# A change to a kernel

A Trainium2 kernel in Tile for eight cores. Each change is traced through the code before it is run; then its result is given, and at the end why.

## The inputs

From the reference program:

~~~python
D_MODEL = 2048
BATCH = 1
SEQ = 256
DEPTH = 2
GRID_W = 64
HEAD_DIM = 128
NA_HEADS = 4
NA_WIN_ROWS = 8
NA_WIN_COLS = 16
MLA_HEADS = 6
MLA_Q_RANK = 512
MLA_KV_RANK = 256
MLA_NOPE = 128
MLA_ROPE = 64
MLA_V = 128
MLA_Q_BLOCK = 128
ROPE_THETA = 10000.0
SWA_HEADS = 6
SWA_KV_HEADS = 2
SWA_WINDOW = 128
SWA_BLOCK = 128
D_A = NA_HEADS * HEAD_DIM
D_B = MLA_HEADS * MLA_V
D_C = SWA_HEADS * HEAD_DIM
D_MIX = D_A + D_B + D_C
IN_A = 3 * D_A
IN_B = MLA_Q_RANK + MLA_KV_RANK + MLA_ROPE
IN_C = (SWA_HEADS + 2 * SWA_KV_HEADS) * HEAD_DIM
D_IN = IN_A + IN_B + IN_C
D_FF = -(-8 * D_MODEL // (3 * 256)) * 256
DEEPNORM_ALPHA = (2 * DEPTH) ** 0.25
DEEPNORM_BETA = (8 * DEPTH) ** -0.25
LN_EPS = 1e-5
RMS_EPS = 1e-6
NEG_INF = -1e30
kernel_name = "hybrid_parallel_heads_encoder"
~~~

The reference program's inputs, by name, type and shape, before any split over the cores:

~~~text
x: bfloat16 [1, 256, 2048]
c: bfloat16 [1, 2048]
w_ada: bfloat16 [2, 2048, 12288]
b_ada: bfloat16 [2, 12288]
w_in: bfloat16 [2, 2048, 3648]
na_rpb: bfloat16 [2, 4, 15, 31]
mla_q_norm: bfloat16 [2, 512]
mla_kv_norm: bfloat16 [2, 256]
mla_w_uq: bfloat16 [2, 512, 1152]
mla_w_ukv: bfloat16 [2, 256, 1536]
swa_sink: bfloat16 [2, 6]
out_norm_g: bfloat16 [2, 2048]
w_o: bfloat16 [2, 2048, 2048]
ln1_g: bfloat16 [2, 2048]
ln1_b: bfloat16 [2, 2048]
w_gu: bfloat16 [2, 2048, 11264]
w_down: bfloat16 [2, 5632, 2048]
ln2_g: bfloat16 [2, 2048]
ln2_b: bfloat16 [2, 2048]
~~~

## The kernel

This version passes the check below. Parts that the changes do not touch are left out, as marked.

~~~python
import ml_dtypes
import numpy as np
import concourse.bass as bass
from concourse import mybir
BF = mybir.dt.bfloat16
HF = mybir.dt.float16
F32 = mybir.dt.float32
ACT = mybir.ActivationFunctionType
ALU = mybir.AluOpType
AX = mybir.AxisListType
G8 = [list(range(8))]
D, S, L = 2048, 256, 2
FF = 5632
FFC = FF // 8
CIN = 456
ALPHA = float((2 * L) ** 0.25)
S128 = float(128 ** -0.5)
S192 = float(192 ** -0.5)
NEG = -1e30
NAQ, NAK, NAV = 0, 512, 1024
CQ, CKV, KR = 1536, 2048, 2304
SWQ, SWK, SWV = 2368, 3136, 3392
ADA_BUFS = 4
PCS = ((0, 5), (5, 10), (10, 14), (14, 16))
FBLK = (128, 128, 64, 128, 128, 128)
def input_shard_spec():
    return {"w_in": (None, None, ("core_a", "core_b", "hbm"))}
# ... lines 28 to 85 left out
    cc = np.zeros((128, 2), np.float32)
# ... lines 87 to 104 left out
def kernel(tc, ins, outs):
    nc = tc.nc
    C = {k: nc.inline_tensor(v, name=f"const_{k}") for k, v in _constants().items()}
    full = lambda t: t[tuple(slice(None) for _ in t.shape)]
    I = {k: full(v) for k, v in ins.items()}
# ... lines 110 to 119 left out
    ):
        V, A, PE, P = nc.vector, nc.scalar, nc.tensor, nc.gpsimd
        def mm_ps():
            return pmm.tile([128, 512], F32, name="mm", tag="mm")
        def tp_ps(dt=HF):
            return ptp.tile([128, 1024], dt, name="tp", tag="tp")
        def st_ps():
            return pst.tile([128, 512], F32, name="st", tag="st")
        def warm(n):
            ps = mm_ps()
            for _ in range(n):
                PE.matmul(ps[:], lhsT=identb[:], rhs=wsrc[:], start=True, stop=True)
        ident = cst.tile([128, 128], HF, name="ident")
        ones = cst.tile([128, 1], F32, name="ones")
        cbf = cst.tile([128, 2, 256], F32, name="cbf")
        rq = cst.tile([64, 2, 32], F32, name="rq")
        wsrc = cst.tile([128, 512], BF, name="wsrc")
        nc.vector.memset(wsrc[:], 0.0)
        chain = []
        DEPTH = 3
        pend = []
        gate = []
        def dep(inst, on):
            tc.add_manual_dep(
                inst.ins, on.ins.name,
                mybir.DependencyInfo(mybir.DependencyClass.Sync, mybir.DependencyReason.DATA),
                reason="throttle",
            )
        def wload(dst, src):
            inst = nc.sync.dma_start(out=dst, in_=src)
            if len(chain) >= DEPTH:
                dep(inst, chain[-DEPTH])
            if gate:
                dep(inst, gate.pop())
            chain.append(inst)
            return inst
        def pump(n, after=None):
            gate.clear()
            if after is not None:
                gate.append(after)
            for _ in range(n):
                if pend:
                    pend.pop(0)()
            gate.clear()
        def enq(r, alloc, *srcs):
            cell = []
            def one(f):
                def go():
                    if not cell:
                        cell.append(alloc())
                        r.append(cell[0])
                    dst, src = f(cell[0])
                    wload(dst, src)
                return go
            pend.extend(one(f) for f in srcs)
        def gather(dst, src, pat, kind="repeat"):
            with tc.collective(replica_groups=G8, shared_outs=[dst], sems=1) as cc:
                (recv,) = cc.sems
                inc = cc.remote_dma_broadcast_einops(dst, src, remote_sem=recv, **{kind: pat})
                cc.wait_inc(recv, inc, acquire=[dst])
        mhalf = cst.tile([128, 32], F32, name="mhalf")
        V.memset(mhalf[:], -0.5)
        def rsqrt_(ap):
            return P.tensor_tensor(out=ap, in0=ap, in1=mhalf[:, 0:ap.shape[1]], op=ALU.pow)
        def gather_u(uT, fill):
            with tc.collective(replica_groups=G8, shared_outs=[uT[:]], sems=2) as cc:
                incs = []
                for i in range(2):
                    src = fill(i)
                    incs.append(cc.remote_dma_broadcast_einops(
                        uT[:, 8 * i:8 * i + 8, :].rearrange("p a (r t) -> p a r t", r=8), src,
                        remote_sem=cc.sems[i], repeat="R p a t -> S p a R t"))
                for i in range(2):
                    cc.wait_inc(cc.sems[i], incs[i], acquire=[uT[:, 8 * i:8 * i + 8, :]])
        def cload(name, shape, dt, src=None):
            t = cst.tile(shape, dt, name=f"c_{name}")
            nc.sync.dma_start(out=t[:], in_=full(C[name]) if src is None else src)
            return t
        adav = I["w_ada"].rearrange("l (k p) f -> l p k f", p=128)
        def load_ada(l, v, tags=None):
            r = []
            for hh in range(2):
                def alloc(hh=hh):
                    if tags is None:
                        return wts.tile([128, 8, 256], BF, name="ada", tag="ada", bufs=ADA_BUFS)
                    return wts.tile([128, 8, 256], BF, name="ada_" + tags[hh], tag=tags[hh])
                enq(r, alloc, lambda w, hh=hh: (w[:], adav[l][:, 8 * hh:8 * hh + 8, bass.ds(pid * 256 + v * 2048, 256)]))
            return r
        rowsC = cst.tile([128, 128], BF, name="rowsC")
        rowsD = cst.tile([64, 128], BF, name="rowsD")
        rowsB = cst.tile([96, 2, 128], BF, name="rowsB")
        V.memset(rowsD[:], 0.0)
        identb = cload("identb", [128, 128], BF)
        V.memset(ones[:], 1.0)
        V.tensor_copy(out=ident[:], in_=identb[:])
        crow = cst.tile([16, 128], BF, name="crow")
        nc.sync.dma_start(out=crow[:], in_=I["c"].rearrange("o (k p) -> (o k) p", p=128))
        xin = [wts.tile([128, 2048], BF, name=f"xin{h}", tag=f"wgB{h}") for h in range(2)]
        xv = I["x"].rearrange("o (h p) d -> p (o h) d", p=128)
        wload(xin[0][:], xv[:, 0, :])
        pid = nc.partition_id()
        a0 = [load_ada(0, 0, ("wgA0", "wgA1")), load_ada(0, 1, ("wgA2", "wgA3"))]
        pump(4)
        nc.sync.dma_start(out=rowsB[:], in_=I["b_ada"].rearrange("l (k p) -> k l p", p=128))
        wload(xin[1][:], xv[:, 1, :])
        k32 = cload("k32", [128, 260], F32)
        ka = cload("ka", [128, 320], HF)
        perm = ka[0:64, 0:64]
        hs = ka[0:6, 64:320].rearrange("p (t m) -> p t m", t=2)
        rk = k32[:, 0:256].rearrange("p (a h c) -> p a h c", a=2, h=2)
        cc_, slp = k32[:, 256:258], k32[:, 258:260]
        xmine = wts.tile([32, 2048], BF, name="xmine", tag="wgB3")
        sinkT = cst.tile([6, 2], BF, name="sinkT")
        toep = cst.tile([128, L, 158], BF, name="toep")
        def small_params():
            nc.sync.dma_start(out=rowsD[0:32, :], in_=I["out_norm_g"].rearrange("l (k p) -> (l k) p", p=128))
            nc.sync.dma_start(out=rowsD[32:40, :], in_=I["mla_q_norm"].rearrange("l (k p) -> (l k) p", p=128))
            nc.sync.dma_start(out=rowsD[40:44, :], in_=I["mla_kv_norm"].rearrange("l (k p) -> (l k) p", p=128))
            for l in range(L):
                nc.sync.dma_start(out=rowsD[44 + 2 * l:46 + 2 * l, :], in_=I["b_ada"][l][bass.ds(pid * 256 + 4096, 256)].rearrange("(j p) -> j p", p=128))
            nc.sync.dma_start(out=sinkT[:], in_=I["swa_sink"].rearrange("l h -> h l"))
        def toep_params():
            for i, n in enumerate(("ln1_g", "ln1_b", "ln2_g", "ln2_b")):
                nc.sync.dma_start(out=rowsC[32 * i:32 * i + 32, :], in_=I[n].rearrange("l (k p) -> (l k) p", p=128))
            nc.sync.dma_start(out=kb[:], in_=full(C["kb"]))
            nc.sync.dma_start(out=xmine[:], in_=I["x"].rearrange("o s d -> (o s) d")[bass.ds(pid * 32, 32), :])
        def toep_load():
            rflat = I["na_rpb"].flatten()
            off = 7 * 31 + 15 - 31 - (pid // 2) * 31 - (pid % 2) * 32
            for h in range(4):
                b = rflat[bass.ds(off + h * 465, 2060)]
                nc.sync.dma_start(
                    out=toep[32 * h:32 * h + 32],
                    in_=bass.AP(tensor=b.tensor, offset=b.offset, ap=[[1, 32], [4 * 465, L], [1, 158]]),
                )
        def load_win(l):
            r = []
            src = I["w_in"][l].rearrange("(k p) f -> p k f", p=128)
            for i in range(4):
                enq(r, lambda i=i: wts.tile([128, 4, CIN], BF, name=f"win{i}"), lambda w, i=i: (w[:], src[:, 4 * i:4 * i + 4, :]))
            return r
        def load_mla(l):
            r = []
            s = I["mla_w_uq"][l].rearrange("(k p) f -> p k f", p=128)
            s2 = I["mla_w_ukv"][l].rearrange("(k p) f -> p k f", p=128)
            enq(r, lambda: wts.tile([128, 4, 1152], BF, name="wuq"), *[lambda w, i=i: (w[:, 2 * i:2 * i + 2], s[:, 2 * i:2 * i + 2]) for i in range(2)])
            enq(r, lambda: wts.tile([128, 2, 1536], BF, name="wukv"), *[lambda w, i=i: (w[:, i:i + 1], s2[:, i:i + 1]) for i in range(2)])
            return r
        def load_wo(l):
            r = []
            src = I["w_o"][l].rearrange("(k p) f -> p k f", p=128)
            for i in range(2):
                enq(r, lambda i=i: wts.tile([128, 8, 256], BF, name=f"wo{i}"), lambda w, i=i: (w[:], src[:, 8 * i:8 * i + 8, bass.ds(pid * 256, 256)]))
            return r
        def load_gu(l):
            src = I["w_gu"][l].rearrange("(k p) (g f) -> p k g f", p=128, g=2)
            r = []
            for nm_, o, n in (("wgA", 0, 320), ("wgB", 320, 384)):
                for q in range(4):
                    enq(r, lambda q=q, n=n, nm_=nm_: wts.tile([128, 2, 4, n], BF, name=f"{nm_}{q}", tag=f"{nm_}{q}"),
                        *[lambda w, i=i, q=q, o=o, n=n: (w[:, i], src[:, 4 * q:4 * q + 4, i, bass.ds(pid * FFC + o, n)]) for i in range(2)])
            return r
        def load_down(l):
            r = []
            o = 0
            for k, n in enumerate(FBLK):
                enq(r, lambda k=k: wts.tile([128, D], BF, name=f"wd{k}"), lambda w, o=o: (w[:], I["w_down"][l][bass.ds(pid * FFC + o, 128), :]))
                o += n
            return r
        pT = cst.tile([128, 192 + 128 + 64], F32, name="pT")
# ... lines 290 to 295 left out
        cT = cst.tile([128, 16], F32, name="cT")
        ps = tp_ps(BF)
        PE.transpose(ps[:, 0:16], crow[:], identb[0:16, 0:16])
        V.tensor_copy(out=cT[:], in_=ps[:, 0:16])
        cT = cT[:]
        th = cst.tile([128, 16], F32, name="th")
        cond = cst.tile([128, 16], BF, name="cond")
        A.activation(th[:], cT, ACT.Tanh, scale=0.5)
        A.preload_act_table_set("natural_log_exp_and_others")
        V.scalar_tensor_tensor(out=th[:], in0=th[:], scalar=1.0, in1=cT, op0=ALU.add, op1=ALU.mult)
        V.tensor_scalar_mul(cond[:], th[:], 0.5)
        mods = [cst.tile([128, 6, 16], F32, name=f"mod{l}") for l in range(L)]
        last = [None]
        def mod_steps(vs, tiles):
            n = len(vs)
            ps = st_ps()
            def step(i, j):
                for k in range(16):
                    PE.matmul(
                        ps[:, 2 * i + j:2 * i + j + 1], lhsT=tiles[i][k // 8][:, k % 8, j * 128:j * 128 + 128],
                        rhs=cond[:, k:k + 1], start=(k == 0), stop=(k == 15),
                    )
            def fin():
                mine = tmp.tile([128, 2 * n], F32, name=f"modm{n}")
                last[0] = V.tensor_copy(out=mine[:], in_=ps[:, 0:2 * n])
                return mine
            return [lambda i=i, j=j: step(i, j) for i in range(n) for j in range(2)], fin
        def mod_mm(vs, tiles):
            steps, fin = mod_steps(vs, tiles)
            for f in steps:
                f()
            return fin()
        def mod_fin(l, vs, allm):
            for i, v in enumerate(vs):
                V.tensor_tensor(
                    out=mods[l][:, v, :].rearrange("p (r j) -> p r j", j=2),
                    in0=allm[:, :, 2 * i:2 * i + 2], in1=bT[:, l, v, :].rearrange("p (r j) -> p r j", j=2), op=ALU.add,
                )
                if v in (1, 4):
                    V.tensor_scalar_add(mods[l][:, v, :], mods[l][:, v, :], 1.0)
                if v == 5:
                    V.tensor_scalar(out=mods[l][:, v, :], in0=mods[l][:, v, :], scalar1=1.0, scalar2=0.5, op0=ALU.add, op1=ALU.mult)
        def mod_part(l, vs, tiles):
            mine = mod_mm(vs, tiles)
            allm = tmp.tile([128, 8, 2 * len(vs)], F32, name=f"moda{len(vs)}")
            gather(allm[:], mine[:], "R p f -> S p R f")
            mod_fin(l, vs, allm)
        g1own = cst.tile([128, L, 2], F32, name="g1own")
        def mod_g1(l, mine):
            V.tensor_tensor(out=g1own[:, l, :], in0=mine, in1=ownbT[:, l, :], op=ALU.add)
            V.tensor_scalar_add(g1own[:, l, :], g1own[:, l, :], 1.0)
        def bc(ap, n):
            return ap.unsqueeze(2).to_broadcast([128, ap.shape[1], n])
        uT = act.tile([128, 16, 256], HF, name="uT", tag="uT")
        xT = act.tile([128, 16, 256], BF, name="xT", tag="proj")
        def x_half(h):
            for b0 in (0, 8):
                ps = tp_ps(BF)
                for b in range(8):
                    PE.transpose(ps[:, b * 128:b * 128 + 128], xin[h][:, (b0 + b) * 128:(b0 + b) * 128 + 128], identb[:])
                (V.tensor_copy if b0 == 0 else A.copy)(
                    out=xT[:, b0:b0 + 8, 128 * h:128 * h + 128], in_=ps[:].rearrange("p (b t) -> p b t", b=8))
        def u_half(h):
            for b in range(16):
                o_ = uT[:, b, 128 * h:128 * h + 128]
                i_ = xT[:, b, 128 * h:128 * h + 128]
                if b % 4 in (0, 2) or (h == 1 and b % 4 == 3):
                    V.tensor_scalar(out=o_, in0=i_, scalar1=mods[0][:, 1, b:b + 1], scalar2=mods[0][:, 0, b:b + 1], op0=ALU.mult, op1=ALU.add)
                elif b % 4 == 1:
                    A.activation(o_, i_, ACT.Identity, bias=mods[0][:, 0, b:b + 1], scale=mods[0][:, 1, b:b + 1])
                else:
                    P.tensor_scalar(out=o_, in0=i_, scalar1=mods[0][:, 1, b:b + 1], scalar2=mods[0][:, 0, b:b + 1], op0=ALU.mult, op1=ALU.add)
        x_half(0)
        mine0 = mod_mm([0, 1], a0)
        W = dict(win=load_win(0))
        pump(4, last[0])
        allm0 = tmp.tile([128, 8, 4], F32, name="moda2")
        gather(allm0[:], mine0[:], "R p f -> S p R f")
        ps = tp_ps(BF)
        PE.transpose(ps[:, 0:96], rowsB[:, 0, :], identb[0:96, 0:96])
        PE.transpose(ps[:, 96:192], rowsB[:, 1, :], identb[0:96, 0:96])
        V.tensor_copy(out=pT[:, 0:192], in_=ps[:, 0:192])
        warm(3)
        x_half(1)
        warm(2)
        pb = cst.tile([128, 960], BF, name="c_pb")
        wload(pb[:], full(C["pb"])[bass.ds(pid, 1)].rearrange("o p h -> p (o h)"))
        cb0 = pb[:, 0:256]
        sel = pb[:, 896:960].rearrange("p (h q) -> p h q", h=2)
        kb = cst.tile([128, 1024], HF, name="c_kb")
        rev = kb[:, 0:128]
        ysel = kb[:, 128:1024].rearrange("p (s m) -> p s m", s=7)
        W["mla"] = load_mla(0)
        pump(1)
        small_params()
        toep_load()
        W["wo"] = load_wo(0)
        a_rest = [load_ada(0, v, (f"wd{2 * i}", f"wd{2 * i + 1}")) for i, v in enumerate((2, 3, 4))]
        W["gu"] = load_gu(0)
        mod_fin(0, [0, 1], allm0)
        u_half(0)
        sinks = cst.tile([128, 2, L], F32, name="sinks")
        bias0 = cst.tile([128, L, 256], F32, name="bias0")
        kpeT = cst.tile([128, 256], HF, name="kpeT")
        qpeT = cst.tile([128, 6, 32], HF, name="qpeT")
        V.memset(kpeT[:], 0.0)
        V.memset(qpeT[:], 0.0)
        scl = cst.tile([128, 2], F32, name="scl")
        V.memset(scl[:, 1:2], S128)
        gep = cst.tile([128, 4], F32, name="gep")
        V.memset(gep[:, 0:1], 512e-6)
        V.memset(gep[:, 1:4], 768e-6)
        agT = cst.tile([128, 4, 2, 16], F32, name="agT")
        def late_setup():
            ps = tp_ps(BF)
            PE.transpose(ps[:, 0:64], rowsD[:], identb[0:64, 0:64])
            V.tensor_copy(out=pT[:, 320:384], in_=ps[:, 0:64])
            ps = st_ps()
            for t in range(2):
                PE.matmul(ps[:, 2 * t:2 * t + 2], lhsT=hs[:, t, :], rhs=sinkT[:], start=True, stop=True)
            V.tensor_copy(out=sinks[:], in_=ps[:, 0:4].rearrange("p (t l) -> p t l", l=L))
            V.tensor_scalar(out=sinks[:, 0, :], in0=sinks[:, 0, :], scalar1=cc_[:, 0:1], scalar2=-1.0, op0=ALU.add, op1=ALU.mult)
            V.tensor_scalar_mul(sinks[:, 1, :], sinks[:, 1, :], -1.0)
            V.tensor_scalar_mul(ogT[:, :, 0:4], ogT[:, :, 0:4], float(512 ** 0.5))
            V.tensor_scalar_mul(ogT[:, :, 4:16], ogT[:, :, 4:16], float(768 ** 0.5))
            for i in range(2):
                V.tensor_scalar_mul(cbf[:, i, :], pb[:, 256 + 256 * i:512 + 256 * i], slp[:, i:i + 1])
            V.tensor_tensor(out=rq[:].rearrange("p a q -> p (a q)"), in0=pb[0:64, 768:832], in1=pb[0:64, 832:896], op=ALU.add)
        def ln_setup():
            ps = tp_ps(BF)
            PE.transpose(ps[:, 0:128], rowsC[:], identb[:])
            V.tensor_copy(out=pT[:, 192:320], in_=ps[:, 0:128])
            V.tensor_scalar_mul(agT[:], lnT, ALPHA)
        def bias_setup():
            for l in range(L):
                for i in range(4):
                    V.scalar_tensor_tensor(out=bias0[:, l, 64 * i:64 * i + 64], in0=toep[:, l, 31 * i:31 * i + 64], scalar=-1.0 / S128, in1=cb0[:, 64 * i:64 * i + 64], op0=ALU.mult, op1=ALU.add)
        xres = act.tile([128, 16, 32], F32, name="xres", tag="xres", bufs=2)
        def own_x():
            ps = tp_ps(BF)
            for b in range(16):
                PE.transpose(ps[:, b * 32:b * 32 + 32], xmine[:, b * 128:b * 128 + 128], identb[0:32, 0:32])
            V.tensor_scalar_mul(xres[:].rearrange("p b t -> p (b t)"), ps[:, 0:512], ALPHA)
        lnlast = [None]
        LNEXP, TANH = "natural_log_exp_and_others", "exp_and_others"
        onesb = cst.tile([128, 128], BF, name="onesb")
        V.memset(onesb[:], 1.0)
        leps = cst.tile([128, 1], F32, name="leps")
        V.memset(leps[:], 1e-5)
        class LN:
            def __init__(self, l, which, want):
                self.r = tmp.tile([128, 16, 32], F32, name="lnr")
                self.rs = tmp.tile([128, 16, 2, 32], BF, name="lnsq")
                self.ps = st_ps()
                self.l, self.which, self.want = l, which, want
            def prep(self):
                g, b = lnT[:, 2 * self.which, self.l, :], lnT[:, 2 * self.which + 1, self.l, :]
                self.gsc, self.gsh = g, b
                if self.want is not None:
                    ml, vsc, vsh = self.want
                    gb = tmp.tile([128, 2, 16], F32, name="lngb")
                    V.tensor_tensor(out=gb[:, 0], in0=g, in1=mods[ml][:, vsc, :], op=ALU.mult)
                    V.tensor_tensor(out=gb[:, 1], in0=b, in1=mods[ml][:, vsc, :], op=ALU.mult)
                    V.tensor_tensor(out=gb[:, 1], in0=gb[:, 1], in1=mods[ml][:, vsh, :], op=ALU.add)
                    self.gsc, self.gsh = gb[:, 0], gb[:, 1]
            def piece(self, b0, b1, src):
                r = self.r[:, b0:b1]
                V.tensor_tensor(out=r, in0=src, in1=xres[:, b0:b1], op=ALU.add)
                A.activation(self.rs[:, b0:b1, 1, :], r, ACT.Square)
                V.tensor_copy(out=self.rs[:, b0:b1, 0, :], in_=r)
                for b in range(b0, b1):
                    PE.matmul(self.ps[:, 0:64], lhsT=onesb[:], rhs=self.rs[:, b].rearrange("p s t -> p (s t)"), start=(b == 0), stop=(b == 15))
            def stats(self):
                v = tmp.tile([128, 32], F32, name="lnv")
                self.rb = tmp.tile([128, 32], F32, name="lnrb")
                self.nm = tmp.tile([128, 32], F32, name="lnnm")
                A.activation(v[:], self.ps[:, 0:32], ACT.Square, scale=1.0 / D)
                V.tensor_scalar_mul(self.nm[:], self.ps[:, 0:32], -1.0 / D)
                V.scalar_tensor_tensor(out=v[:], in0=self.ps[:, 32:64], scalar=1.0 / D, in1=v[:], op0=ALU.mult, op1=ALU.subtract)
                A.activation(v[:], v[:], ACT.Ln, bias=leps[:])
                A.activation(self.rb[:], v[:], ACT.Exp, scale=-0.5)
                if self.want is not None:
                    warm(8)
            def out(self, dst, b0, b1):
                n = b1 - b0
                a = self.r[:, b0:b1]
                c = tmp.tile([128, 8, 32], F32, name="lnc")[:, 0:n]
                V.tensor_tensor(out=a, in0=a, in1=self.nm[:].unsqueeze(1).to_broadcast([128, n, 32]), op=ALU.add)
                V.tensor_tensor(out=c, in0=a, in1=bc(self.gsc[:, b0:b1], 32), op=ALU.mult)
                V.tensor_tensor(out=c, in0=c, in1=self.rb[:].unsqueeze(1).to_broadcast([128, n, 32]), op=ALU.mult)
                lnlast[0] = V.tensor_tensor(out=dst, in0=c, in1=bc(self.gsh[:, b0:b1], 32), op=ALU.add)
            def residual(self):
                x = act.tile([128, 16, 32], F32, name="xres", tag="xres", bufs=2)
                V.tensor_tensor(out=x[:], in0=self.r[:], in1=self.rb[:].unsqueeze(1).to_broadcast([128, 16, 32]), op=ALU.mult)
                V.tensor_tensor(out=x[:], in0=x[:], in1=bc(agT[:, 2 * self.which, self.l, :], 32), op=ALU.mult)
                V.tensor_tensor(out=x[:], in0=x[:], in1=bc(agT[:, 2 * self.which + 1, self.l, :], 32), op=ALU.add)
                return x
        def ln_gather(ln):
            u = tmp.tile([128, 16, 32], HF, name="lnu", tag="ckT")
            uT = act.tile([128, 16, 256], HF, name="uT", tag="uT")
            def fill(i):
                ln.out(u[:, 8 * i:8 * i + 8, :], 8 * i, 8 * i + 8)
                return u[:, 8 * i:8 * i + 8, :]
            gather_u(uT, fill)
            return uT, ln.residual()
        for l in range(L):
            mod = mods[l]
            pjm = act.tile([128, 2, CIN], HF, name="pjm", tag="pjm")
            proj = act.tile([128, 2, 8, CIN], HF, name="proj", tag="proj")
            pss = [None, None]
            def win_mm(h, k0, k1):
                if pss[h] is None:
                    pss[h] = mm_ps()
                for k in range(k0, k1):
                    PE.matmul(pss[h][:, 0:CIN], lhsT=uT[:, k, 128 * h:128 * h + 128], rhs=W["win"][k // 4][:, k % 4, :], start=(k == 0), stop=(k == 15))
            with tc.collective(replica_groups=G8, shared_outs=[proj[:]], sems=2) as cc:
                incs = []
                if l == 0:
                    u_half(1)
# ... lines 515 to 520 left out
                for h in range(2):
                    if l > 0:
                        win_mm(h, 0, 16)
                    ps = pss[h]
                    e1 = A.copy(out=pjm[:, h, :], in_=ps[:, 0:CIN])
                    incs.append(cc.remote_dma_broadcast_einops(proj[:, h], pjm[:, h], remote_sem=cc.sems[h], repeat="R p f -> S p R f"))
                for h in range(2):
                    cc.wait_inc(cc.sems[h], incs[h], acquire=[proj[:, h]])
            if l == 0:
                pump(3, e1)
                toep_params()
                pump(2 + 6)
            else:
                pump(10, e1)
            if l == 0:
                late_setup()
            prh = [proj[:, h].rearrange("p r f -> p (r f)") for h in range(2)]
            rst = tmp.tile([128, 2], F32, name="rst")
            ckn = tmp.tile([128, 2, 256], HF, name="ckn")
            kro = tmp.tile([128, 2, 64], HF, name="kro")
            kT = act.tile([128, 6, 256], HF, name="kT", tag="kT")
            ckT = tmp.tile([128, 2, 256], HF, name="ckT")
            knT = act.tile([128, 6, 256], HF, name="knT", tag="knT")
            vM = act.tile([128, 2, 6, 128], HF, name="vM", tag="vM")
            jk = lambda: tmp.tile([128, 256], F32, name="junk", tag="ft1", bufs=2)
            wuq, wukv = W["mla"]
            rp = [None]
            def kstat(h):
                a = prh[h][:, CKV:CKV + 256]
                V.tensor_tensor_reduce(out=jk()[:], in0=a, in1=a, scale=1.0 / 256, scalar=1e-6, op0=ALU.mult, op1=ALU.add, accum_out=rst[:, h:h + 1])
                rp[0] = rsqrt_(rst[:, h:h + 1])
            def krope(h):
                a = prh[h]
                kt = tmp.tile([128, 2, 64], F32, name="kt", tag="lnr")
                k0 = P.tensor_tensor(out=kt[:, 0], in0=a[:, KR:KR + 64], in1=rk[:, 0, h], op=ALU.mult)
                dep(k0, rp[0])
                P.tensor_tensor(out=kt[:, 1, 0:32], in0=a[:, KR + 32:KR + 64], in1=rk[:, 1, h, 0:32], op=ALU.mult)
                P.tensor_tensor(out=kt[:, 1, 32:64], in0=a[:, KR:KR + 32], in1=rk[:, 1, h, 32:64], op=ALU.mult)
                P.tensor_tensor(out=kro[:, h], in0=kt[:, 0], in1=kt[:, 1], op=ALU.add)
            def ktrans(h):
                a = prh[h]
                p0, p1 = tp_ps(), tp_ps()
                for g in range(4):
                    PE.transpose(p0[:, g * 128:g * 128 + 128], a[:, NAK + g * 128:NAK + g * 128 + 128], ident[:])
                for g in range(2):
                    PE.transpose(p1[:, g * 128:128 + g * 128], a[:, SWK + g * 128:SWK + g * 128 + 128], ident[:])
                V.tensor_copy(out=kT[:, 0:4, 128 * h:128 * h + 128], in_=p0[:, 0:512].rearrange("p (g t) -> p g t", g=4))
                A.copy(out=kT[:, 4:6, 128 * h:128 * h + 128], in_=p1[:, 0:256].rearrange("p (g t) -> p g t", g=2))
            def kvnorm(h):
                V.tensor_scalar_mul(ckn[:, h, :], prh[h][:, CKV:CKV + 256], rst[:, h:h + 1])
            def cktrans(h):
                for g in range(2):
                    ps = tp_ps()
                    PE.transpose(ps[:, 0:128], ckn[:, h, g * 128:g * 128 + 128], ident[:])
                    o_ = ckT[:, g, 128 * h:128 * h + 128]
                    if g == 0:
                        V.tensor_scalar_mul(o_, ps[:, 0:128], kgT[:, l, 0:1])
                    else:
                        A.activation(o_, ps[:, 0:128], ACT.Copy, scale=kgT[:, l, 1:2])
            def kpe(h):
                ps = tp_ps()
                PE.transpose(ps[0:64, 0:128], kro[:, h, :], ident[:])
                (V.tensor_copy if h == 0 else A.copy)(out=kpeT[0:64, 128 * h:128 * h + 128], in_=ps[0:64, 0:128])
            def kn(h):
                for h3 in range(2):
                    ps = mm_ps()
                    for j in range(3):
                        hd = 3 * h3 + j
                        for k in range(2):
                            PE.matmul(ps[:, 128 * j:128 * j + 128], lhsT=wukv[:, k, hd * 256:hd * 256 + 128], rhs=ckT[:, k, 128 * h:128 * h + 128], start=(k == 0), stop=(k == 1))
                    (A.copy if h3 == 0 else V.tensor_copy)(out=knT[:, 3 * h3:3 * h3 + 3, 128 * h:128 * h + 128], in_=ps[:, 0:384].rearrange("p (a t) -> p a t", a=3))
            wv = wukv[:].rearrange("p k (h c) -> p k h c", h=6)
            def vup(h):
                for h0, n, ev in ((0, 4, A.copy if h == 0 else V.tensor_copy), (4, 2, A.copy)):
                    ps = mm_ps()
                    for k in range(2):
                        PE.matmul(ps[:, 0:128 * n].rearrange("p (a c) -> p a c", a=n), lhsT=ckT[:, k, 128 * h:128 * h + 128], rhs=wv[:, k, h0:h0 + n, 128:256], start=(k == 0), stop=(k == 1))
                    ev(out=vM[:, h, h0:h0 + n, :], in_=ps[:, 0:128 * n].rearrange("p (a c) -> p a c", a=n))
            heads = [("na", i) for i in range(4)] + [("mla", i) for i in range(6)] + [("swa", i) for i in range(6)]
            pTs, rdens, prs = [None] * 4, [None] * 4, [None] * 4
            nms = [tmp.tile([128, 1], F32, name="nm", bufs=4) for _ in range(4)]
            dens = [tmp.tile([128, 1], F32, name="den", bufs=4) for _ in range(4)]
            scs = [tmp.tile([128, 258], F32, name="sc", bufs=4) for _ in range(4)]
# ... lines 604 to 616 left out
            def sm_min(t, ps):
                bias = (bias0[:, l, :], wsrc[:, 0:256], cbf[:, 0, :], cbf[:, 1, :])[t]
                scale = (S128, scl[:, 0:1], scl[:, 1:2], S128)[t]
                V.tensor_tensor_reduce(out=scs[t][:, 0:256], in0=ps[:, 0:256], in1=bias, scale=scale, scalar=-NEG if t < 2 else scs[t][:, 256:257],
                                       op0=ALU.add, op1=ALU.min, accum_out=nms[t][:])
            def sm_exp(t):
                n = 257 if t >= 2 else 256
                prs[t] = tmp.tile([128, 258], HF, name="pr", bufs=4)
                A.activation(prs[t][:, 0:n], scs[t][:, 0:n], ACT.Exp, bias=nms[t][:], scale=-1.0, accum_out=dens[t][:])
            def flip(t):
                rdens[t] = tmp.tile([128, 1], F32, name="rd", bufs=4)
                V.reciprocal(rdens[t][:], dens[t][:])
                pps = tp_ps()
                for h in range(2):
                    PE.transpose(pps[:, h * 128:h * 128 + 128], prs[t][:, h * 128:h * 128 + 128], ident[:])
                pt = tmp.tile([128, 2, 128], HF, name="pt", bufs=4)
                V.tensor_copy(out=pt[:].rearrange("p h q -> p (h q)"), in_=pps[:, 0:256])
                pTs[t] = pt
            yss = tmp.tile([128, 4], F32, name="yss")
            ysb = tmp.tile([128, 4, 128], HF, name="ysb", tag="snd", bufs=2)
            def pv(t, act=False):
                ops = mm_ps()
                for g in range(4):
# ... lines 640 to 653 left out
            def ysplit(c):
                V.tensor_copy(out=ysh[:, c, 0], in_=yss[:, c])
                V.tensor_tensor(out=ysh[:, c, 1], in0=yss[:, c], in1=ysh[:, c, 0], op=ALU.subtract)
            def norm_sum(to, srcs):
                mms = [(ti, sl, x) for ti, sl in srcs for x in range(2)]
                for i, (ti, sl, x) in enumerate(mms):
                    PE.matmul(nps[:, to:to + 1], lhsT=ysel[:, sl, :], rhs=ysh[:, ti, x:x + 1], start=(i == 0), stop=(i == len(mms) - 1))
            def norm_rs(a, b):
                A.activation(yrs[:, a:b], nps[:, a:b], ACT.Ln, bias=gep[:, a:a + 1])
                A.activation(yrs[:, a:b], yrs[:, a:b], ACT.Exp, scale=-0.5)
# ... lines 664 to 682 left out
            cqT = tmp.tile([128, 4, 32], HF, name="cqT")
# ... lines 684 to 691 left out
            qT = tmp.tile([128, 10, 32], HF, name="qT")
            A.activation(qT[:].rearrange("p a t -> p (a t)"), qps1[:, 0:320], ACT.Copy, scale=-1.0)
            krope(1)
            sq = tmp.tile([128, 4, 32], F32, name="sq", tag="qt2")
# ... lines 696 to 698 left out
            sq1 = tmp.tile([128, 2, 32], F32, name="sq1")
            sq4 = tmp.tile([128, 4, 32], F32, name="sq4")
# ... lines 701 to 706 left out
            qa = tmp.tile([64, 192], HF, name="qa")
# ... lines 708 to 712 left out
            qt1 = tmp.tile([64, 6, 32], F32, name="qt1", tag="lnsq")
# ... lines 714 to 723 left out
            qt2 = tmp.tile([64, 6, 32], F32, name="qt2")
# ... lines 725 to 732 left out
            qnT = tmp.tile([128, 6, 32], HF, name="qnT")
# ... lines 734 to 752 left out
            ysh = tmp.tile([128, 4, 2], BF, name="ysh")
            nps = st_ps()
            yrs = tmp.tile([128, 4], F32, name="yrs")
# ... lines 756 to 768 left out
            yT = tmp.tile([128, 16, 32], HF, name="yT")
            yall = act.tile([128, 16, 8, 32], HF, name="yall", tag="uT")
            with tc.collective(replica_groups=G8, shared_outs=[yall[:]], sems=2) as cc:
                incs = []
                rvs = []
                for t in range(4):
                    rv = tmp.tile([128, 128], HF, name="rv", bufs=4)
                    if t < 2:
                        V.tensor_scalar_mul(rv[:], rev, yrs[:, t:t + 1])
                    else:
                        A.activation(rv[:], rev, ACT.Copy, scale=yrs[:, t:t + 1])
                    rvs.append(rv)
                for hh in range(2):
                    yps = mm_ps()
                    for j in range(2):
                        t = 2 * hh + j
                        PE.matmul(yps[:, 128 * j:128 * j + 128], lhsT=ysb[:, t, :], rhs=rvs[t][:], start=True, stop=True)
                    e2 = V.tensor_tensor(out=yT[:, 8 * hh:8 * hh + 8], in0=yps[:, 0:256].rearrange("p (a t) -> p a t", a=8), in1=bc(ogT[:, l, 8 * hh:8 * hh + 8], 32), op=ALU.mult)
                    incs.append(cc.remote_dma_broadcast_einops(yall[:, 8 * hh:8 * hh + 8], yT[:, 8 * hh:8 * hh + 8], remote_sem=cc.sems[hh], repeat="R p a t -> S p a R t"))
                for hh in range(2):
                    cc.wait_inc(cc.sems[hh], incs[hh], acquire=[yall[:, 8 * hh:8 * hh + 8]])
            pump(4, e2)
            steps[1]()
            mod_g1(l, fin2()[:])
            warm(9)
            osb = tmp.tile([128, 8, 2, 32], HF, name="osb", tag="snd", bufs=2)
            orc = tmp.tile([128, 8, 2, 32], HF, name="orc", tag="yT")
            allm34 = tmp.tile([128, 8, 4], F32, name="moda2")
            with tc.collective(replica_groups=G8, shared_outs=[orc[:], allm34[:]], sems=2) as cc:
                wps = [mm_ps(), mm_ps()]
                for kh in range(2):
# ... lines 800 to 802 left out
                for j in range(2):
                    ps = wps[j]
                    i_ = ps[:, 0:256].rearrange("p (r t) -> p r t", r=8)
                    if j == 0:
                        V.tensor_scalar_mul(osb[:, :, j, :], i_, g1own[:, l, j:j + 1])
                    else:
                        e3 = A.activation(osb[:, :, j, :], i_, ACT.Copy, scale=g1own[:, l, j:j + 1])
                inc1 = cc.remote_dma_broadcast_einops(orc[:], osb[:], remote_sem=cc.sems[1], rearrange="R p S j t -> S p R j t")
                if l == 0:
                    own_x()
                    ln_setup()
                mine34 = mod_mm([3, 4], a_rest[1:3])
                inc2 = cc.remote_dma_broadcast_einops(allm34[:], mine34[:], remote_sem=cc.sems[0], repeat="R p f -> S p R f")
                cc.wait_inc(cc.sems[1], inc1, acquire=[orc[:]])
                cc.wait_inc(cc.sems[0], inc2, acquire=[allm34[:]])
            a5 = load_ada(l, 5)
            W["down"] = load_down(l)
            if l + 1 < L:
                an = [load_ada(1, 0), load_ada(1, 1)]
                W["win"] = load_win(l + 1)
                W["mla"] = load_mla(l + 1)
                W["wo"] = load_wo(l + 1)
            pump(6 if l == 0 else 5, e3)
            ln = LN(l, 0, (l, 4, 3))
            orv = orc[:].rearrange("p r j t -> p (r j) t")
            for i in range(2):
                ln.piece(8 * i, 8 * i + 8, orv[:, 8 * i:8 * i + 8])
            mod_fin(l, [3, 4], allm34)
            ln.prep()
            ln.stats()
            A.preload_act_table_set(TANH)
            uT, xres = ln_gather(ln)
            pump(6 + 2 + 6 if l == 0 else 99, lnlast[0])
            hT = act.tile([128, 6, 256], HF, name="hT", tag="kT")
            V.memset(hT[64:128, 2, :], 0.0)
            wg = lambda k, g, c, n: (W["gu"][k // 4][:, g, k % 4, c:c + n] if c < 320 else W["gu"][4 + k // 4][:, g, k % 4, c - 320:c - 320 + n])
            co = 0
            for a, n in enumerate(FBLK):
                ps = mm_ps()
                if n == 128:
                    pg, pu = ps[:, 0:256], ps[:, 256:512]
                    for g, o in ((0, pg), (1, pu)):
                        for k in range(16):
                            PE.matmul(o, lhsT=wg(k, g, co, n), rhs=uT[:, k, :], start=(k == 0), stop=(k == 15))
                else:
                    pg, pu = ps[0:64, 0:256], ps[64:128, 0:256]
                    for k in range(16):
                        for g, o in ((0, pg), (1, pu)):
                            PE.matmul(o, lhsT=wg(k, g, co, n), rhs=uT[:, k, :], start=(k == 0), stop=(k == 15), tile_position=(0, 64 * g))
                co += n
                t1 = tmp.tile([128, 256], F32, name="ft1", bufs=2)
                t2 = tmp.tile([128, 258], F32, name="ft2", tag="sc", bufs=4)
                A.activation(t1[0:n], pg, ACT.Tanh, scale=0.5)
                t2v = t2[:, 0:256] if n == 128 else t2[64:128, 0:256]
                V.scalar_tensor_tensor(out=t2v, in0=t1[0:n], scalar=1.0, in1=pg, op0=ALU.add, op1=ALU.mult)
                V.tensor_tensor(out=hT[0:n, a, :], in0=t2v, in1=pu, op=ALU.mult)
                if a == 2:
                    steps, fin5 = mod_steps([5], [a5])
                if a in (2, 3):
                    steps[a - 2]()
                if a == 3:
                    mine5 = fin5()
                    allm5 = tmp.tile([128, 8, 2], F32, name="moda1", bufs=2)
                    gather(allm5[:], mine5[:], "R p f -> S p R f")
                    if l + 1 < L:
                        pump(4 + 3)
            A.preload_act_table_set(LNEXP)
            mod_fin(l, [5], allm5)
            sps = pst.tile([128, 512], F32, name="st", tag="st")
            nmod = l + 1 < L
            rcvs = [act.tile([128, 8, 32 * (b - a)], HF, name="rcv", tag=t) for t, (a, b) in zip(("knT", "vM", "pjm", "pjm2"), PCS)]
            allmn = tmp.tile([128, 8, 4], F32, name="moda2")
            def ffn_sum(pc):
                a, b = PCS[pc]
                if pc == 3:
                    ln.prep()
                for rr in range(8):
                    PE.matmul(sps[:, 32 * a:32 * b], lhsT=ident[:], rhs=rcvs[pc][:, rr, :], start=(rr == 0), stop=(rr == 7))
                ln.piece(a, b, sps[:, 32 * a:32 * b].rearrange("p (b t) -> p b t", b=b - a))
            with tc.collective(replica_groups=G8, shared_outs=[x[:] for x in rcvs] + ([allmn[:]] if nmod else []), sems=4 + nmod) as cc:
                incs = []
                for pc, (ba, bz) in enumerate(PCS):
                    snd = tmp.tile([128, 8, bz - ba, 32], HF, name="snd", tag="snd", bufs=2)
                    for bb in range(ba, bz):
                        ps = mm_ps()
                        for k, n in enumerate(FBLK):
                            PE.matmul(ps[:, 0:256], lhsT=W["down"][k][:, bb * 128:bb * 128 + 128], rhs=hT[:, k, :], start=(k == 0), stop=(k == 5))
                        if nmod:
# ... lines 891 to 895 left out
                        if bb % 2 == 0:
                            V.tensor_scalar_mul(o_, i_, mods[l][:, 5, bb:bb + 1])
                        else:
                            e5 = A.activation(o_, i_, ACT.Copy, scale=mods[l][:, 5, bb:bb + 1])
                        if nmod and bb == 7:
                            pump(2, e5)
                        if nmod and bb == 11:
                            pump(1, e5)
                    incs.append(cc.remote_dma_broadcast_einops(rcvs[pc][:], snd[:].rearrange("p s b t -> p s (b t)"), remote_sem=cc.sems[pc], rearrange="R p S f -> S p R f"))
                    if pc == 2 and nmod:
                        minen = finn()
                        incm = cc.remote_dma_broadcast_einops(allmn[:], minen[:], remote_sem=cc.sems[4], repeat="R p f -> S p R f")
                    if pc == 2:
                        ln = LN(l, 1, (l + 1, 1, 0) if nmod else None)
                    if pc >= 1:
                        cc.wait_inc(cc.sems[pc - 1], incs[pc - 1], acquire=[rcvs[pc - 1][:]])
                    if pc >= 2:
                        ffn_sum(pc - 2)
                if nmod:
                    cc.wait_inc(cc.sems[4], incm, acquire=[allmn[:]])
                    mod_fin(1, [0, 1], allmn)
                ffn_sum(2)
                cc.wait_inc(cc.sems[3], incs[3], acquire=[rcvs[3][:]])
                warm(2)
                ffn_sum(3)
            if nmod:
                a_rest = [load_ada(1, v, (f"wd{2 * i}", f"wd{2 * i + 1}")) for i, v in enumerate((2, 3, 4))]
                W["gu"] = load_gu(1)
                pump(4, e5)
            ln.stats()
            if l + 1 < L:
                uT, xres = ln_gather(ln)
                pump(2, lnlast[0])
        xo = tmp.tile([128, 16, 32], BF, name="xo", tag="ckT")
        ov = out.rearrange("o (r p) d -> p (o r) d", p=32)
        cuts = ((0, 4), (4, 8), (8, 12), (12, 14), (14, 16))
        falls = [pl.tile([32, 8, 128 * (b - a)], BF, name="fall", tag=t) for pl, t, (a, b) in zip((act, act, wts, act, wts), ("uT", "proj", "wuq", "kT", "wd5"), cuts)]
        with tc.collective(replica_groups=G8, shared_outs=[x[:] for x in falls], sems=5) as cc:
            incs = []
            for q, (a, b) in enumerate(cuts):
                ln.out(xo[:, a:b], a, b)
                ps = tp_ps(BF)
                n = 128 * (b - a)
                for i in range(b - a):
                    PE.transpose(ps[0:32, i * 128:i * 128 + 128], xo[:, a + i, :], identb[:])
                fin = tmp.tile([32, 512], BF, name="fin", tag="ft1", bufs=2)
                A.copy(out=fin[:, 0:n], in_=ps[0:32, 0:n])
                incs.append(cc.remote_dma_broadcast_einops(falls[q][:], fin[:, 0:n], remote_sem=cc.sems[q], repeat="R p f -> S p R f"))
            for q in range(5):
                cc.wait_inc(cc.sems[q], incs[q], acquire=[falls[q][:]])
        for q, (a, b) in enumerate(cuts):
            nc.sync.dma_start(out=ov[:, :, 128 * a:128 * b], in_=falls[q][:])
~~~

## The check

Each version is built for the chip and then run in the instruction-level simulator with its race detector on. The run must end, and the outputs must be finite and agree with the reference within bounds. A version can fail by a data race, a semaphore race, a deadlock, NaN or inf, wrong values, a read of memory that it has not written, or a refusal by the build. The simulator fills memory that was never written with NaN and refuses most reads of bytes that still belong to an earlier tile. Tile gives a tile its slot at its first write; tiles of one tag take their slots in the order in which the code first writes them, while other ready work may be reordered; a deadlock over slots is found when the kernel is built.

## Change 1, to the kernel above

~~~diff
--- before.py
+++ after.py
@@ -463,6 +463,7 @@
                 V.tensor_tensor(out=r, in0=src, in1=xres[:, b0:b1], op=ALU.add)
                 A.activation(self.rs[:, b0:b1, 1, :], r, ACT.Square)
                 V.tensor_copy(out=self.rs[:, b0:b1, 0, :], in_=r)
+            def sums(self, b0, b1):
                 for b in range(b0, b1):
                     PE.matmul(self.ps[:, 0:64], lhsT=onesb[:], rhs=self.rs[:, b].rearrange("p s t -> p (s t)"), start=(b == 0), stop=(b == 15))
             def stats(self):
@@ -470,19 +471,24 @@
                 self.rb = tmp.tile([128, 32], F32, name="lnrb")
                 self.nm = tmp.tile([128, 32], F32, name="lnnm")
                 A.activation(v[:], self.ps[:, 0:32], ACT.Square, scale=1.0 / D)
+                V.scalar_tensor_tensor(out=v[:], in0=self.ps[:, 32:64], scalar=1.0 / D, in1=v[:], op0=ALU.mult, op1=ALU.subtract)
                 V.tensor_scalar_mul(self.nm[:], self.ps[:, 0:32], -1.0 / D)
-                V.scalar_tensor_tensor(out=v[:], in0=self.ps[:, 32:64], scalar=1.0 / D, in1=v[:], op0=ALU.mult, op1=ALU.subtract)
                 A.activation(v[:], v[:], ACT.Ln, bias=leps[:])
                 A.activation(self.rb[:], v[:], ACT.Exp, scale=-0.5)
                 if self.want is not None:
                     warm(8)
-            def out(self, dst, b0, b1):
-                n = b1 - b0
+            def center(self, b0, b1, eng=None):
                 a = self.r[:, b0:b1]
-                c = tmp.tile([128, 8, 32], F32, name="lnc")[:, 0:n]
-                V.tensor_tensor(out=a, in0=a, in1=self.nm[:].unsqueeze(1).to_broadcast([128, n, 32]), op=ALU.add)
-                V.tensor_tensor(out=c, in0=a, in1=bc(self.gsc[:, b0:b1], 32), op=ALU.mult)
-                V.tensor_tensor(out=c, in0=c, in1=self.rb[:].unsqueeze(1).to_broadcast([128, n, 32]), op=ALU.mult)
+                (eng or V).tensor_tensor(out=a, in0=a, in1=self.nm[:].unsqueeze(1).to_broadcast([128, b1 - b0, 32]), op=ALU.add)
+            def gain(self, b0, b1):
+                if b0 % 8 == 0:
+                    self.c = tmp.tile([128, 8, 32], F32, name="lnc", bufs=2)
+                c = self.c[:, b0 % 8:(b1 - 1) % 8 + 1]
+                V.tensor_tensor(out=c, in0=self.r[:, b0:b1], in1=bc(self.gsc[:, b0:b1], 32), op=ALU.mult)
+                return c
+            def scale(self, c):
+                V.tensor_tensor(out=c, in0=c, in1=self.rb[:].unsqueeze(1).to_broadcast([128, c.shape[1], 32]), op=ALU.mult)
+            def shift(self, dst, c, b0, b1):
                 lnlast[0] = V.tensor_tensor(out=dst, in0=c, in1=bc(self.gsh[:, b0:b1], 32), op=ALU.add)
             def residual(self):
                 x = act.tile([128, 16, 32], F32, name="xres", tag="xres", bufs=2)
@@ -493,8 +499,15 @@
         def ln_gather(ln):
             u = tmp.tile([128, 16, 32], HF, name="lnu", tag="ckT")
             uT = act.tile([128, 16, 256], HF, name="uT", tag="uT")
+            ln.center(0, 8)
+            c = [ln.gain(0, 8), None]
             def fill(i):
-                ln.out(u[:, 8 * i:8 * i + 8, :], 8 * i, 8 * i + 8)
+                ln.scale(c[i])
+                if i == 0:
+                    ln.center(8, 16)
+                ln.shift(u[:, 8 * i:8 * i + 8, :], c[i], 8 * i, 8 * i + 8)
+                if i == 0:
+                    c[1] = ln.gain(8, 16)
                 return u[:, 8 * i:8 * i + 8, :]
             gather_u(uT, fill)
             return uT, ln.residual()
@@ -822,11 +835,12 @@
                 W["win"] = load_win(l + 1)
                 W["mla"] = load_mla(l + 1)
                 W["wo"] = load_wo(l + 1)
-            pump(6 if l == 0 else 5, e3)
+            pump(6 if l == 0 else 5, last[0])
             ln = LN(l, 0, (l, 4, 3))
             orv = orc[:].rearrange("p r j t -> p (r j) t")
             for i in range(2):
                 ln.piece(8 * i, 8 * i + 8, orv[:, 8 * i:8 * i + 8])
+                ln.sums(8 * i, 8 * i + 8)
             mod_fin(l, [3, 4], allm34)
             ln.prep()
             ln.stats()
@@ -879,6 +893,10 @@
                 for rr in range(8):
                     PE.matmul(sps[:, 32 * a:32 * b], lhsT=ident[:], rhs=rcvs[pc][:, rr, :], start=(rr == 0), stop=(rr == 7))
                 ln.piece(a, b, sps[:, 32 * a:32 * b].rearrange("p (b t) -> p b t", b=b - a))
+                if pc:
+                    ln.sums(*PCS[pc - 1])
+                if pc == 3:
+                    ln.sums(*PCS[3])
             with tc.collective(replica_groups=G8, shared_outs=[x[:] for x in rcvs] + ([allmn[:]] if nmod else []), sems=4 + nmod) as cc:
                 incs = []
                 for pc, (ba, bz) in enumerate(PCS):
@@ -916,7 +934,6 @@
                     mod_fin(1, [0, 1], allmn)
                 ffn_sum(2)
                 cc.wait_inc(cc.sems[3], incs[3], acquire=[rcvs[3][:]])
-                warm(2)
                 ffn_sum(3)
             if nmod:
                 a_rest = [load_ada(1, v, (f"wd{2 * i}", f"wd{2 * i + 1}")) for i, v in enumerate((2, 3, 4))]
@@ -928,20 +945,39 @@
                 pump(2, lnlast[0])
         xo = tmp.tile([128, 16, 32], BF, name="xo", tag="ckT")
         ov = out.rearrange("o (r p) d -> p (o r) d", p=32)
-        cuts = ((0, 4), (4, 8), (8, 12), (12, 14), (14, 16))
-        falls = [pl.tile([32, 8, 128 * (b - a)], BF, name="fall", tag=t) for pl, t, (a, b) in zip((act, act, wts, act, wts), ("uT", "proj", "wuq", "kT", "wd5"), cuts)]
-        with tc.collective(replica_groups=G8, shared_outs=[x[:] for x in falls], sems=5) as cc:
+        cuts = tuple((4 * q, 4 * q + 4) for q in range(4))
+        falls = [pl.tile([32, 8, 512], BF, name="fall", tag=t) for pl, t in zip((act, act, wts, act), ("uT", "proj", "wuq", "kT"))]
+        with tc.collective(replica_groups=G8, shared_outs=[x[:] for x in falls], sems=4) as cc:
             incs = []
-            for q, (a, b) in enumerate(cuts):
-                ln.out(xo[:, a:b], a, b)
+            def send(q):
+                a, b = cuts[q]
                 ps = tp_ps(BF)
-                n = 128 * (b - a)
-                for i in range(b - a):
+                for i in range(4):
                     PE.transpose(ps[0:32, i * 128:i * 128 + 128], xo[:, a + i, :], identb[:])
                 fin = tmp.tile([32, 512], BF, name="fin", tag="ft1", bufs=2)
-                A.copy(out=fin[:, 0:n], in_=ps[0:32, 0:n])
-                incs.append(cc.remote_dma_broadcast_einops(falls[q][:], fin[:, 0:n], remote_sem=cc.sems[q], repeat="R p f -> S p R f"))
-            for q in range(5):
+                A.copy(out=fin[:], in_=ps[0:32, 0:512])
+                incs.append(cc.remote_dma_broadcast_einops(falls[q][:], fin[:], remote_sem=cc.sems[q], repeat="R p f -> S p R f"))
+            cs = [None] * 4
+            for q in (0, 1):
+                ln.center(*cuts[q])
+                cs[q] = ln.gain(*cuts[q])
+            ln.scale(cs[0])
+            ln.center(*cuts[2])
+            ln.shift(xo[:, 0:4], cs[0], *cuts[0])
+            send(0)
+            ln.scale(cs[1])
+            cs[2] = ln.gain(*cuts[2])
+            ln.shift(xo[:, 4:8], cs[1], *cuts[1])
+            send(1)
+            ln.scale(cs[2])
+            ln.center(*cuts[3])
+            ln.shift(xo[:, 8:12], cs[2], *cuts[2])
+            send(2)
+            cs[3] = ln.gain(*cuts[3])
+            ln.scale(cs[3])
+            ln.shift(xo[:, 12:16], cs[3], *cuts[3])
+            send(3)
+            for q in range(4):
                 cc.wait_inc(cc.sems[q], incs[q], acquire=[falls[q][:]])
         for q, (a, b) in enumerate(cuts):
             nc.sync.dma_start(out=ov[:, :, 128 * a:128 * b], in_=falls[q][:])
~~~

### Trace

1. The hunks in order.
 - `piece` loses its matmul loop, which becomes `sums` (PSUM tile `self.ps`, tag `st`).
 - `stats`: the `scalar_tensor_tensor` on `v` moves ahead of the `nm` product.
 - `out` is split into `center`, `gain`, `scale` and `shift`. Tag `lnc` gets `bufs=2`.
 - `ln_gather`: `center` and `gain` move ahead of and between the fills.
 - Attention tail: the gate of `pump` goes from `e3` to `last[0]`, and `sums` is called after each `piece`.
 - `ffn_sum`: `sums` lags one piece. `warm(2)` goes.
 - Output: five cuts become four of 4 blocks. `falls` become `[32, 8, 512]` BF in tags `uT`, `proj`, `wuq`, `kT`; `wd5` is dropped; sems go from 5 to 4.

2. Does every block reach the statistics once?
 - First LN: i=0 gives `sums(0, 8)` and i=1 gives `sums(8, 16)`.
 - Second LN: pc=0 gives none, pc=1 blocks 0..4, pc=2 blocks 5..9, pc=3 blocks 10..13 and then 14..15.
 - `start` falls on b=0 only and `stop` on b=15 only. The columns are 0:64 throughout, and `stats` follows. All 16 are summed in order.

3. Can another group clear the `has_written` bits of `ln.ps` between pieces? The Trainium skill's PSUM page says a first matmul clears its whole bank in the quadrants written. `sps` and `self.ps` are two live `st` tiles, each 128×512 F32 = 2048 bytes, one full bank. Every `ffn_sum` group starts in the bank of `sps`, and `warm` writes an `mm` tile. The bits of `ln.ps` survive.
 The first write of `ln.ps` moves from the call for pc=0 to the call for pc=1. No printed `st` tile is first written between the two, since `finn()` has already run, so the tag order holds.

4. `stats`: Square writes `v` from `ps[:, 0:32]`. The moved instruction then computes `ps[:, 32:64]/D - v`, with one PSUM input and one SBUF input, which is legal for VectorE. `nm` reads only `ps`. Same values, and `nm` exists before `center`.

5. Slices and slots of `lnc`.
 - `gain(0, 8)`: 0%8=0, new slot, `c[:, 0:8]`. `gain(8, 16)`: second slot, `c[:, 0:8]`.
 - Output: q=0 is new and gives 0:4. q=1 has b0=4 and keeps the tile, giving 4:(7%8+1)=8. q=2 is new, 0:4. q=3 has b0=12, giving 4:8.
 - `cs[1]` is read by `scale` and `shift` before `gain` for q=3, and q=2 went to the other slot. Each quarter sees center, gain, scale, shift in that order.
 - `residual` runs after `gather_u`, so both halves of `r` are centred exactly once.

6. Is the new gate able to deadlock? `last[0]` is the copy in `mod_mm([3, 4], a_rest[1:3])`. It consumes tiles enqueued before `a5`, and the gated loads are the ones enqueued after. `mod_steps` is printed enough to show `last[0]` assigned in `fin`. The matmuls do not need the gated loads, so no cycle appears.

7. The four sends: `incs[0..3]` pair with `cc.sems[0..3]`, and each wait acquires its own `falls[q]`. The PSUM tile supplies 512 columns to `fin`, a [32, 512] BF tile of 1024 bytes, the size of an `ft1` slot. `out` receives columns 512q to 512q+512. Nothing is missing or doubled.

8. Space is where tags changed. A `fall` takes 8·512·2 = 8192 bytes per partition.
 - `uT` is 8192 already, `proj` is 2·8·456·2 = 14592, and `wuq` is 4·1152·2 = 9216. All three hold it.
 - `kT` held 6·256·2 = 3072, and the old cut (12, 14) made it 8·256·2 = 4096. It becomes 8192, up 4096.
 - `lnc` is 1024 per slot. A second slot adds 1024 if the pool default is one, which the explicit `bufs` elsewhere suggest; the pool lines are left out.
 - `wd5` stays 4096 because of the down weights.
 Growth is 5120 bytes, so a sum is needed.

9. The sum in bytes per partition, 32-byte padding, one slot by default.
 - `cst`: cbf 2048, kb 2048, bias0 2048, pb 1920, pT 1536, k32 1056, wsrc 1024, mods 768, ka 640, toep 640, rowsB, kpeT and agT 512 each, qpeT 384, the six 256-byte matrices ident, identb, rowsC, rowsD, crow and onesb 1536, rq 256, mhalf 128, cT and th 128, and eight tiles of 32 (ones, sinkT, cond, g1own, sinks, scl, gep, leps) 256. Total 17952.
 - `wts`: ada 4·4096 = 16384, win 4·3648 = 14592, wuq 9216, wukv 6144, wo 8192, wgA 4·5120 = 20480, wgB 4·6144 = 24576, wd 6·4096 = 24576. Total 124160.
 - `act` after: uT 8192, proj 14592, xres 4096, pjm 2048, pjm2 1024, kT 8192, knT 3072, vM 3072. Total 44288.
 - `tmp` after: modm and moda 320, lnr 2048, lnsq 2048, lngb, lnv, lnrb and lnnm 512, lnc 2048, ckT 1024, rst 32, ckn 1024, kro 256, ft1 2048, nm and den 256, sc 4·1056 = 4224, pr 4·544 = 2176, rd 128, pt 2048, yss 32, snd 2·2560 = 5120, cqT 256, qT 640, qt2 768, sq1 256, sq4 512, qa 384, qnT 384, ysh and yrs 64, yT 1024, rv 1024. Total 30656.
 Sum: 17952 + 124160 + 44288 + 30656 = 217056.

10. Against what limit? The Trainium skill's SBUF page gives 224 KiB active less a 16 KiB descriptor scratch, about 208 KiB or 212992 bytes. Before the change the sum is 211936, which fits with 1056 to spare. After it, 217056 exceeds the limit by 4064. The `kT` growth alone (216032) exceeds it by 3040, so the guess about `lnc` does not decide. Tiles in lines left out could only raise the total. What stays open is the pool defaults and whether this build reserves the full scratch.

11. Weighing. The arithmetic, slot order, semaphores and PSUM groups all close. The one place that does not is `kT`, widened from 4096 to 8192 in a kernel that sits about 1 KiB under the usable size. Allocation comes before any run, so a refusal for lack of SBUF space would be met first. If the scratch were smaller than assumed, the version would be expected to pass.

Verdict before the run: the build refuses it (chance of passing: 33 in 100).

### Result

The version was refused by the build.

~~~text
ValueError: Not enough space for pool "tmp" with 29.9375 kb per partition, max_allocated=0 in MemoryType.SB. There was 25.8125 kb per partition left
Pool allocated at kernel.py:127
~~~

## Trying a fix

Steps 8 to 10 found the fault. The message asks 29.9375 kb for `tmp`, exactly their 30656 bytes, with 25.8125 kb (26432) left: 4224 short. Undoing the `kT` growth alone returns 4096, so the second `lnc` slot matters too, contrary to step 10.

~~~diff
--- before.py
+++ after.py
@@ -483,5 +483,5 @@
             def gain(self, b0, b1):
                 if b0 % 8 == 0:
-                    self.c = tmp.tile([128, 8, 32], F32, name="lnc", bufs=2)
+                    self.c = tmp.tile([128, 8, 32], F32, name="lnc", tag="sc", bufs=4)
                 c = self.c[:, b0 % 8:(b1 - 1) % 8 + 1]
                 V.tensor_tensor(out=c, in0=self.r[:, b0:b1], in1=bc(self.gsc[:, b0:b1], 32), op=ALU.mult)
@@ -947,5 +947,5 @@
         ov = out.rearrange("o (r p) d -> p (o r) d", p=32)
         cuts = tuple((4 * q, 4 * q + 4) for q in range(4))
-        falls = [pl.tile([32, 8, 512], BF, name="fall", tag=t) for pl, t in zip((act, act, wts, act), ("uT", "proj", "wuq", "kT"))]
+        falls = [pl.tile([32, 8, 512], BF, name="fall", tag=t) for pl, t in zip((act, act, wts, wts), ("uT", "proj", "wuq", "wukv"))]
         with tc.collective(replica_groups=G8, shared_outs=[x[:] for x in falls], sems=4) as cc:
             incs = []
~~~

`kT` falls from 8192 to 3072 bytes and `wukv` grows from 6144 to 8192, so 29504 bytes remain for `tmp`. Its own need falls by 2048 to 28608, leaving 896 spare. The `lnc` tiles now take turns with `scs` and `t2` in four `sc` slots, whose earlier users finish before the norm. The second-layer `wukv` has had its last reader by the output. Left-out lines and a race hidden by the refusal are the remaining risks. Chance of passing: 83 in 100.

The patched version passed the check.

The pass confirms that both edits together bring the pools within the space; neither was run alone. It says nothing of which left-out lines read `wukv`, and the patched version was not run on a chip. The patch cures the fault for the check. It gives up the separate `lnc` slots, so those tiles can wait for `scs` or `t2`. A 6144-byte `wgB` slot could grow instead of `wukv`. The words "contrary to step 10" above are false: the `kT` growth alone does overflow, as step 10 says, though by 3200 and not 3040; what it does not show is that undoing it suffices.

## Why change 1 failed

The deciding rule is that a pool must fit in the SBUF bytes that the pools before it leave, and that a tag's slot is as large as the largest tile placed in it.

Before the change the pools fitted with 896 bytes spare. The `(12, 14)` cut held the `kT` slot to 4096, and `lnc` had one slot of 1024. The change adds 4096 and 1024, 5120 in all.

On a chip. The build refuses this version, so no program exists and nothing reaches a chip.

The trace in hindsight. Steps 8 to 10 decided it: the `kT` and `lnc` growth, summed against the usable size. The `tmp` total of step 9 equals the message's figure exactly, which bears out the guess of one slot by default in `tmp`.

Step 10 is false in its margins. "exceeds the limit by 4064" should be 4224, "fits with 1056 to spare" should be 896, and "exceeds it by 3040" should be 3200. Against the assumed limit of 212992, the bytes not left for `tmp` come to 186560, where step 9 has 186400 for `cst`, `wts` and `act`; the printed message does not show where the 160 bytes lie.

Step 11 calls `kT` the one place that does not close; `lnc` alone overflows too, by 128. Step 6 is false where it says that the gated loads are those enqueued after `a5`: by the printed pumps, `pump(6 if l == 0 else 5, last[0])` takes only loads of `W["gu"]`, which were enqueued before `a5` and after `a_rest`. The matmuls of `mod_mm` read `a_rest`, whose loads stand ahead of these, and `cond`, made at setup, so its finding of no cycle is not upset, and the patched version, which keeps that gate, passed.

Steps 9 and 10 rested on pool lines left out. Step 3 leaned on the partly omitted `finn` lines. The doubt about the scratch is settled as far as the refusal goes.

To carry over. When a change widens a tile placed in a shared tag or raises `bufs`, compare the new size with the largest tile already in that tag and add the growth to the full pool total, in bytes. Growth of 1024 bytes decides when only 896 are spare.
